# A change to a kernel

A Trainium2 kernel in raw Bass. Each change is traced through the code before it is run; then its result is given, and at the end why.

## The inputs

From the reference program:

~~~python
D_MODEL = 2048
BATCH = 1
SEQ = 256
DEPTH = 1
CHUNK = 64
MEM_LEN = 256
FOX_HEADS = 8
FOX_HEAD_DIM = 128
FOX_WIDTH = FOX_HEADS * FOX_HEAD_DIM
LRU_WIDTH = 1024
LRU_BLOCKS = 8
LRU_BLOCK_DIM = LRU_WIDTH // LRU_BLOCKS
LRU_CONV = 4
LRU_C = 8.0
MEM_HEADS = 4
MEM_HEAD_DIM = 256
MEM_WIDTH = MEM_HEADS * MEM_HEAD_DIM
N_BRANCH = 3
BRANCH_WIDTH = 1024
FFN_HIDDEN = 5632
FFN_CONV = 3
Q_BLOCK = 128
EPS = 1e-6
IN_COLS = 3 * FOX_WIDTH + FOX_HEADS + 2 * LRU_WIDTH + MEM_WIDTH + N_BRANCH * D_MODEL
kernel_name = 'fox_rglru_mem_gated_hybrid'
_drawn_inputs = setup_inputs
def setup_inputs(seed: int = 0) -> dict:
    key = jax.random.key(seed)
    ks = jax.random.split(key, 26)
    L = DEPTH
    f32 = jnp.float32
    def nrm(k, shape, fan_in):
        return jax.random.normal(k, shape, f32) * (fan_in ** -0.5)
    def gain(k, shape):
        return 1.0 + 0.02 * jax.random.normal(k, shape, f32)
    def bias(k, shape):
        return 0.01 * jax.random.normal(k, shape, f32)
    a_c = jax.random.uniform(ks[13], (L, LRU_WIDTH), f32, minval=0.9, maxval=0.999)
    sig = a_c ** (1.0 / LRU_C)
    lru_lambda = jnp.log(sig) - jnp.log1p(-sig)
    return {
        'x': jax.random.normal(ks[0], (BATCH, SEQ, D_MODEL), f32),
        'mem': jax.random.normal(ks[1], (BATCH, MEM_LEN, D_MODEL), f32),
        'g_mix': gain(ks[2], (L, D_MODEL)),
        'w_in': nrm(ks[3], (L, D_MODEL, IN_COLS), D_MODEL),
        'b_f': jax.random.uniform(ks[4], (L, FOX_HEADS), f32, minval=1.0, maxval=6.0),
        'g_q_fox': gain(ks[5], (L, FOX_HEAD_DIM)),
        'g_k_fox': gain(ks[6], (L, FOX_HEAD_DIM)),
        'w_lru_conv': nrm(ks[7], (L, LRU_CONV, LRU_WIDTH), LRU_CONV),
        'b_lru_conv': bias(ks[8], (L, LRU_WIDTH)),
        'w_rg_a': nrm(ks[9], (L, LRU_BLOCKS, LRU_BLOCK_DIM, LRU_BLOCK_DIM), LRU_BLOCK_DIM),
        'b_rg_a': bias(ks[10], (L, LRU_BLOCKS, LRU_BLOCK_DIM)),
        'w_rg_x': nrm(ks[11], (L, LRU_BLOCKS, LRU_BLOCK_DIM, LRU_BLOCK_DIM), LRU_BLOCK_DIM),
        'b_rg_x': bias(ks[12], (L, LRU_BLOCKS, LRU_BLOCK_DIM)),
        'lru_lambda': lru_lambda,
        'g_mem': gain(ks[14], (L, D_MODEL)),
        'w_mem_kv': nrm(ks[15], (L, D_MODEL, 2 * MEM_WIDTH), D_MODEL),
        'g_q_mem': gain(ks[16], (L, MEM_HEAD_DIM)),
        'g_k_mem': gain(ks[17], (L, MEM_HEAD_DIM)),
        'b_gate': bias(ks[18], (L, N_BRANCH, D_MODEL)),
        'w_branch': nrm(ks[19], (L, N_BRANCH, BRANCH_WIDTH, D_MODEL), BRANCH_WIDTH),
        'w_out': nrm(ks[20], (L, D_MODEL, D_MODEL), D_MODEL),
        'g_ffn': gain(ks[21], (L, D_MODEL)),
        'w_ffn_up': nrm(ks[22], (L, D_MODEL, 2 * FFN_HIDDEN), D_MODEL),
        'w_ffn_conv': nrm(ks[23], (L, FFN_CONV, 2 * FFN_HIDDEN), FFN_CONV),
        'b_ffn_conv': bias(ks[24], (L, 2 * FFN_HIDDEN)),
        'w_ffn_down': nrm(ks[25], (L, FFN_HIDDEN, D_MODEL), FFN_HIDDEN),
    }
def setup_inputs(seed=0):
    import zlib
    import numpy as np
    out = dict(_drawn_inputs(seed))
    spreads = {}
    factors = {'g_mix': 6.025,
     'g_q_fox': 8.0,
     'g_k_fox': 8.0,
     'b_lru_conv': 4.009,
     'b_rg_a': 50.786,
     'b_rg_x': 40.59,
     'g_mem': 8.0,
     'g_q_mem': 8.0,
     'g_k_mem': 8.0,
     'b_gate': 31.368,
     'g_ffn': 12.454,
     'b_ffn_conv': 25.305}
    for name, (base, spread) in spreads.items():
        noise = np.random.default_rng([zlib.crc32(name.encode()), seed]).standard_normal(out[name].shape)
        drawn = base * np.exp(spread * noise) if base else spread * noise
        out[name] = jnp.asarray(drawn.astype(out[name].dtype))
    for name, factor in factors.items():
        out[name] = (out[name] * factor).astype(out[name].dtype)
    return out
~~~

## The kernel

This version passes the check below. Parts that the changes do not touch are left out, as marked.

~~~python
from contextlib import ExitStack
import numpy as np
import concourse.bass as bass
from concourse import mybir
ALU = mybir.AluOpType
ACT = mybir.ActivationFunctionType
F32 = mybir.dt.float32
F32R = mybir.dt.float32r
AX_X = mybir.AxisListType.X
P = 128
T = 256
D = 2048
KT = D // P
BW = 1024
BT = BW // P
FFN = 5632
FT = FFN // P
EPS = 1e-6
UK, UC = 4, 256
SLOTS = 4
GELU_C, GELU_S = 0.044715, float(np.sqrt(2.0 / np.pi))
MASKED = -1e30
HR = 40
CW = P + T
COL_Q, COL_K, COL_V, COL_FF = 0, BW, 2 * BW, 3 * BW
COL_LX = 3 * BW + 8
COL_LG, COL_MQ, COL_GATE = COL_LX + BW, COL_LX + 2 * BW, COL_LX + 3 * BW
PHASES = [("mv", 1, 2, 8, 512), ("mk", 1, 2, 8, 512), ("mq", 1, 2, 8, 512), ("lru", 4, 2, 4, 256), ("v", 1, 2, 8, 512),
          ("kq", 1, 4, 8, 512)]
for _q in range(4):
    PHASES += [(f"gate{_q}", 3, 2, 4, 256), (f"branch{_q}", 3, 2, 2, 256)]
PHASES += [("out", 1, 4, KT // 2, 512), ("up", FT // 2, 2, 4, 256), ("down", 1, 4, FT // 2, 512)]
NG = {_name: _ng for _name, _, _ng, _, _ in PHASES}
WIDE = {_name for _name, _, _, _, _cols in PHASES if _cols == 512}
U0, G0 = {}, {}
GROUPS = []
_u = 0
for _name, _n, _ng, _per, _ in PHASES:
    U0[_name], G0[_name] = _u, len(GROUPS)
    for _i in range(_n):
        for _w in range(_ng):
            GROUPS.append((_name, _i, _w, (_ng * (_per - 1) + _w) if _name == "mv" else _u + _per - 1))
            _u += _per
U_ALL = _u
PAR = {}
_c = 0
for _name, _n in [("g_mem", KT), ("g_mix", KT), ("g_ffn", KT), ("b_gate", 3 * KT), ("w_fconv", 3 * 2 * FT),
                  ("b_fconv", 2 * FT), ("w_lconv", 4 * BT), ("b_lconv", BT), ("b_a", BT), ("b_x", BT),
                  ("lam", BT), ("g_q", 1), ("g_k", 1), ("g_qm", 2), ("g_km", 2), ("b_f", 1)]:
    PAR[_name] = _c
    _c += _n
N_PAR = _c
def _attention(masked):
    by_head = lambda *steps: [f"{step}{h}" for h in range(2) for step in steps]
    return {
        "pe": ["scores", "transposes", "values"],
        "act": by_head("exp") + ["weights_copied", "y_hi"],
        "dve": by_head(*(["masked"] if masked else []), "row_max") + by_head("row_inv", "weights") + ["y_lo"],
        "pool": [],
    }
NORMED = [("mk", 0), ("mk", 1), ("mq", 0), ("mq", 1), ("kq", 0), ("kq", 1), ("kq", 2), ("kq", 3)]
NORM_GROUP = [G0[_name] + _w for _name, _w in NORMED]
KINDS = [
    ("mem", 2, _attention(False)),
    ("lru", 4, {
        "pe": ["gates"],
        "act": ["gelu_square", "gate_tanh", "exps", "gelu_tanh", "root", "y_hi"],
        "dve": ["log_a", "ix", "decay_sq", "u", "scan", "gelu", "y", "y_lo"],
        "pool": ["gelu_poly", "gelu_cube", "a_sq"],
    }),
    ("decay", 1, {
        "pe": ["logits"],
        "act": ["exp", "ln"],
        "dve": ["x_low", "w_low", "z_high", "z", "abs", "one_plus", "is_one", "minus_one", "inverse", "ratio", "ratio1",
                "log1p", "log_f", "c", "bias0", "bias1"],
        "pool": [],
    }),
    ("fox", 4, _attention(True)),
]
LEN = {k: {e: len(s) for e, s in steps.items()} for k, _, steps in KINDS}
STEP = {k: {e: {n: j + 1 for j, n in enumerate(s)} for e, s in steps.items()} for k, _, steps in KINDS}
BASE, _sum = {}, {"pe": 0, "act": 0, "dve": 1, "pool": 0}
for _k, _n, _ in KINDS:
    BASE[_k] = dict(_sum)
    for _e in _sum:
        _sum[_e] += _n * LEN[_k][_e]
SIDE_ALL = dict(_sum)
def side_count(kind, m, engine, step):
    return m * LEN[kind][engine] + (BASE[kind][engine] + (STEP[kind][engine][step] if step else 0))
def at(const, i, coef):
    return const if i is None else i * coef + const
def hybrid_layer_kernel(nc, xT, x_rows, memT, first_data, par, shapes_const, w_units, w_ff, w_rg, out):
    with ExitStack() as ctx:
        KB = 1024
        SB0 = 16512
        TOP = 212856
        def sb(name, shape, offset, dt=F32):
            return nc.alloc_sbuf_tensor_at(name, shape, dt, offset=SB0 + int(offset))
        def sem(name):
            return ctx.enter_context(nc.semaphore(name))
        W = sb("W", [P, SLOTS, UK, 2, UC], 0, F32R)
# ... lines 102 to 115 stand in the diff
                       for offsets in ((18, 20), (22, 0))]
# ... lines 117 to 123 stand in the diff
        ff_w = sb("ff_w", [P, KT, HR], T0, F32R)
        mem_v = sb("mem_v", [P, 2, BW], G_0)
        def attention_buffers(tag, bases):
            return {n: sb(f"{tag}_{n}", shape, base) for (n, shape), base in zip(
                [("kT", [P, BT, T]), ("qT", [P, BT, T]), ("S", [P, 2, 2, T]), ("PT", [P, 2, 2, T])], bases)}
        att = {"mem": attention_buffers("mem", [(96 + o) * KB for o in (0, 8, 16, 20)]),
               "fox": attention_buffers("fox", [M0 + o * KB for o in (0, 8, 16, 20)])}
        causal = lambda t: t.rearrange("p h a t -> p h (a t)")[:, :, 0:CW]
        v_all = sb("v_all", [P, 2, BW], M0 + 24 * KB)
        normed = sb("normed", [P, 2, 2 * UC], G_0 + 12 * KB)
        square = {"mem": sb("mem_square", [P, 2, 2 * UC], 120 * KB), "fox": sb("fox_square", [P, 2, 2 * UC], 108 * KB)}
        lx_pad = sb("lx_pad", [P, 2, 3 + T], M0)
        _o = M0 + 2080
        lru = {}
        for n in ["lg", "rg", "xr", "ra", "a", "aa", "tn", "ix", "hs", "gg"]:
            shape = [P, 2, 2, P] if n == "rg" else [P, 2, T]
            lru[n] = sb(f"lru_{n}", shape, _o)
            _o += 2 * KB
        dec = {n: sb(f"dec_{n}", [8, T], G_0 + (12 + j) * KB) for j, n in enumerate(["z", "e", "u", "r"])}
        dec_l = sb("dec_l", [8, T], T0 + 2 * KB + 512)
        c_rows = nc.dram_tensor("c_rows", (8, T), F32, kind="Internal").ap()
        c_all = sb("c_all", [P, 8, T], 96 * KB)
        key_bias = sb("key_bias", [P, 8, CW], G_0)
        gates = sb("gates", [P, 3, 2, 2, T], G_0)
        acc = sb("acc", [P, 2, 2, T], G_0 + 12 * KB)
# ... lines 149 to 159 stand in the diff
            next_free[0] += -(-4 * int(np.prod(shape[1:])) // 32) * 32
            return t
        par_sb = const_sb("par_sb", [P, N_PAR])
        ident = const_sb("ident", [P, P])
        rows_sel = const_sb("rows_sel", [P, 10])
        mask = const_sb("mask", [P, CW])
        ones = const_sb("ones", [P, P])
        half_bg = const_sb("half_bg", [P, 3 * KT])
        half_ba = const_sb("half_ba", [P, BT])
        half_bx = const_sb("half_bx", [P, BT])
        ls4 = const_sb("ls4", [P, BT])
        rstd_tok = const_sb("rstd_tok", [P, 2])
        head_ss = const_sb("head_ss", [P, 2, 4])
        head_rms = const_sb("head_rms", [P, 2, 4])
        mem_eps = const_sb("mem_eps", [P, 2])
        gk_s = const_sb("gk_s", [P, 1])
        gkm_s = const_sb("gkm_s", [P, 2])
        stat = const_sb("stat", [P, 3, 4])
        eps = const_sb("eps", [P, 4])
        ss2 = const_sb("ss2", [P, 2, 4])
        ss2_all = const_sb("ss2_all", [P, 2])
        lam_t = {n: sb(f"lam_{n}", [P, BT], G_0 + 11 * KB + 32 * j) for j, n in enumerate(["t", "e", "u", "m", "d", "l"])}
        assert next_free[0] <= TOP, next_free[0]
        psG = ctx.enter_context(nc.psum_tensor("psG", [P, 4, 512], F32))
        psM = ctx.enter_context(nc.psum_tensor("psM", [P, 4, 512], F32))
        raw_full = [sem(f"raw_full{s}") for s in range(SLOTS)]
        first_copied, first_hi, first_lo = sem("first_copied"), sem("first_hi"), sem("first_lo")
        first_in = [sem(f"first_in{c}") for c in range(3)]
        hi_done, lo_done = sem("hi_done"), sem("lo_done")
        pe_units = sem("pe_units")
        low_copied, evac_done = sem("low_copied"), sem("evac_done")
        side = {e: sem(f"side_{e}") for e in ("pe", "act", "dve", "pool")}
        mem_in = [sem(f"mem_in{c}") for c in range(4)]
        x_in = [sem(f"x_in{c}") for c in range(4)]
        gain_in, par_in, const_in, ff_in, rg_in = sem("gain_in"), sem("par_in"), sem("const_in"), sem("ff_in"), sem("rg_in")
        setup, ones_set, sum_step = sem("setup"), sem("ones_set"), {n: sem(f"sum_step_{n}") for n in ("mem", "x")}
        act_warm = sem("act_warm")
        sq_done = {n: sem(f"sq_done_{n}") for n in ("mem", "x")}
        summed = {n: sem(f"summed_{n}") for n in ("mem", "x")}
        mem_ss, mem_eps_set, mem_root, mem_rstd = sem("mem_ss"), sem("mem_eps_set"), sem("mem_root"), sem("mem_rstd")
        head_squares, head_root, head_inverse, turned, turned_out = \
            sem("head_squares"), sem("head_root"), sem("head_inverse"), sem("turned"), sem("turned_out")
        ss_done, rstd_done = sem("ss_done"), sem("rstd_done")
        x_scaled = sem("x_scaled")
        memX_hi, memX_lo, xX_hi, xX_lo = sem("memX_hi"), sem("memX_lo"), sem("xX_hi"), sem("xX_lo")
        ff_hi, ff_lo = sem("ff_hi"), sem("ff_lo")
        lam_act, lam_dve = sem("lam_act"), sem("lam_dve")
        c_out, c_in = sem("c_out"), sem("c_in")
        lru_conv0, lru_taps = sem("lru_conv0"), sem("lru_taps")
        gate_ready = sem("gate_ready")
        gated, acc_added, merged_hi, merged_lo = sem("gated"), sem("acc_added"), sem("merged_hi"), sem("merged_lo")
        x_tok_in = sem("x_tok_in")
        x2_turned, x2_sq, x2_sum, x2_diag, x2_ss, root_done = \
            sem("x2_turned"), sem("x2_sq"), sem("x2_sum"), sem("x2_diag"), sem("x2_ss"), sem("root_done")
        h2_hi, h2_lo, up_scaled = sem("h2_hi"), sem("h2_lo"), sem("up_scaled")
        conv0, tap1, tap0, gelu_done = sem("conv0"), sem("tap1"), sem("tap0"), sem("gelu_done")
        prod_done, hidden_hi, hidden_lo = sem("prod_done"), sem("hidden_hi"), sem("hidden_lo")
        first_half, out_done = sem("first_half"), sem("out_done")
        out_stored, last_stored = sem("out_stored"), sem("last_stored")
        def p1(name, j, n=1):
            return par_sb[:, bass.ds(j + PAR[name], n)]
        out_rows = out.rearrange("(t p) d -> p t d", p=P)
        def columns(w):
            return slice(w * 512, (w + 1) * 512)
        def turned_x2(k):
            return psM[:, 2 * (k // 4 % 2) + k % 4 // 2, k % 2 * T:(k % 2 + 1) * T]
        def is_zero(m):
            return isinstance(m, int) and m == 0
        def f32(ap):
            return ap.bitcast(F32)
        QUARTER0, QUARTER_UNITS = U0["gate0"], U0["gate1"] - U0["gate0"]
        QUARTER_GROUPS = G0["gate1"] - G0["gate0"]
        quarter_groups = {last + 4 - QUARTER0: (ph[:-1], i, w, g - G0["gate0"])
                          for g, (ph, i, w, last) in enumerate(GROUPS) if ph in ("gate0", "branch0")}
        block = ctx.enter_context(nc.Block())
        @block.sync
        def _(sp):
            def load(u):
                if u >= 2 + SLOTS:
                    sp.wait_ge(lo_done, u - 3)
                sp.dma_start(raw[:, u % SLOTS], w_units[u].rearrange("p (k c) -> p k c", k=UK)).then_inc(raw_full[u % SLOTS], 16)
            for c in range(3):
                sp.dma_start(first_raw[c], first_data[:, c]).then_inc(first_in[c], 16)
            def mem_tiles(c):
                sp.dma_start(mem_raw[:, 4 * c - 2:4 * c + 2], memT[:, 4 * c:4 * c + 4]).then_inc(mem_in[c], 16)
# ... lines 245 to 253 left out
            sp.dma_start(par_sb[:, KT:], par[:, KT:]).then_inc(par_in, 16)
            for c in range(4):
# ... lines 256 to 258 left out
                sp.dma_start(xs[:, 4 * c:4 * c + 4], xT[:, 4 * c:4 * c + 4]).then_inc(x_in[c], 16)
# ... lines 260 to 263 left out
            with sp.Fori(3, U_ALL // SLOTS) as i:
                for s in range(SLOTS):
                    sp.wait_ge(lo_done, i * SLOTS + (s - 3))
                    src = w_units[bass.ds(i * SLOTS + s, 1)].rearrange("a p (k c) -> p (a k) c", k=UK)
                    sp.dma_start(raw[:, s], src).then_inc(raw_full[s], 16)
            for t in range(2):
                sp.wait_ge(out_done, t + 1)
                sp.dma_start(out_rows[:, t, columns(3)], x_tok[:, t, columns(3)]).then_inc(last_stored, 16)
            sp.wait_ge(last_stored, 32)
        @block.tensor
        def _(pe):
            def mm(*a, **kw):
                return nc.tensor.matmul(*a, skip_group_check=True, **kw)
            def group(phase, i, w, operand, hooks, per=4, coef=8, ready=None,
# ... lines 278 to 282 left out
                last = per * UK - 1
                for n in range(per):
# ... lines 285 to 289 left out
                    for k in range(UK):
                        kt = n * UK + k
# ... lines 292 to 350 left out
            def attention_hooks(kind, m):
                A = att[kind]
                last_turn = {"mem": [2, 3], "fox": [5, 6, 7, 7]}[kind][m]
                own_turn = {"mem": [2, 3], "fox": [5, 5, 7, 7]}[kind][m]
# ... lines 355 to 370 left out
                def transposes():
                    pe.wait_ge(turned_out, last_turn + 1)
                    side_waits(dve=side_count(kind, m, "dve", "weights1"))
                    for h in range(2):
                        for kt in range(2):
                            for qt in range(2):
                                if kind == "mem":
                                    o = kt * T + qt * P
                                    ins = nc.tensor.transpose(psM[:, h, o:o + P], A["S"][:, h, qt, kt * P:kt * P + P], ident[:])
# ... lines 380 to 383 left out
                def values():
                    side_waits(act=side_count(kind, m, "act", "weights_copied"))
                    for h in range(2):
                        if kind == "mem":
# ... lines 388 to 409 left out
            def decay_hooks():
                def logits():
                    side_waits(dve=side_count("decay", 0, "dve", None), act=side_count("decay", 0, "act", None))
                    pe.wait_ge(ff_lo, 1)
                    for kt in range(KT):
                        ins = mm(psM[0:HR, 0, :], ff_w[:, kt], X[:, kt], start=kt == 0, stop=kt == KT - 1)
                    done(ins)
                return {1: logits}
            x_op = lambda kt: X[:, kt]
# ... lines 419 to 422 left out
            def mem_sums():
                pe.wait_ge(summed["mem"], 1)
# ... lines 425 to 444 left out
            wide_group("mq", 1, x_op, {1: turn(2), **attention_hooks("mem", 0)})
            plain("lru", None, {1: turn(3, act=side_count("mem", 0, "act", "weights_copied")), **attention_hooks("mem", 1)})
# ... lines 447 to 456 left out
            def quarter(q, first_gate):
# ... lines 458 to 462 left out
                with pe.Fori(0, 3) as n:
                    for w in range(2):
                        group("branch0", n, w,
                              lambda kt: Y[:, bass.ds(n, 1), kt].rearrange("p a h t -> p (a h) t"),
# ... lines 467 to 470 left out
            def turn_x2(w):
                def hook():
# ... lines 473 to 475 left out
                    for d in range(4):
                        for t in range(2):
                            k = 4 * w + d
                            ins = nc.tensor.transpose(turned_x2(k)[:, t * P:(t + 1) * P], x_tok[:, t, k * P:(k + 1) * P], ident[:])
# ... lines 480 to 492 left out
            with pe.Fori(1, FT // 2) as i:
                plain("up", i, {})
            hidden_op = lambda kt: hidden[:, kt]
            per = FT // 2
# ... lines 497 to 501 left out
            for t in range(2):
                for k in range(2):
                    x_hl = hidden_op(FT - 2 + k)
# ... lines 505 to 509 left out
        def build_hooks(table):
            where = {}
            starts = {"normed": [last + 1 for last in (GROUPS[g][3] for g in NORM_GROUP)],
                      "mem": [U0["mq"] + 8 * (m + 1) for m in range(2)],
# ... lines 514 to 523 left out
        def _(act):
# ... lines 525 to 530 left out
            def copy_low(g, last, i=None, coef=8, groups=2):
# ... lines 532 to 535 left out
                nc.scalar.activation(low[:, g % 2], psG[:, b:b + 2, T:], ACT.Copy).then_inc(low_copied, 1)
# ... lines 537 to 542 left out
            def norm_squares(kind, j):
# ... lines 544 to 547 left out
                squared = square["fox" if phase == "kq" else "mem"]
# ... lines 549 to 565 left out
            def turned_copied(kind, j):
# ... lines 567 to 572 left out
                else:
                    dst = att["mem"]["qT" if phase == "mq" else "kT"][:, 4 * w:4 * w + 4].rearrange("p (h d) t -> p h d t", d=2)
# ... lines 575 to 602 left out
            def attention_y(kind, m):
                if kind == "fox":
                    return Y[:, 0, 2 * m:2 * m + 2], psM[:, 2, :].rearrange("p (a t) -> p a t", a=2)
                return Y[:, 2, 4 * m:4 * m + 4], psM[:, 2:4, :].rearrange("p h (a t) -> p (h a) t", a=2)
# ... lines 607 to 611 left out
            def conv0_(kind, m):
# ... lines 613 to 615 left out
                for b in range(2):
                    ins = nc.scalar.activation(L["xr"][:, b], lx_pad[:, b, 3:], ACT.Identity,
                                               bias=p1("b_lconv", m * 2 + b), scale=p1("w_lconv", m * 2 + (3 * BT + b)))
# ... lines 619 to 640 left out
            def lru_hi(kind, m):
                wait(dve=side_count("lru", m, "dve", "y"))
                done(nc.scalar.activation(Y[:, 1, bass.ds(m * 2, 2), 0, :], L["hs"][:], ACT.Copy))
# ... lines 644 to 650 left out
            steps_at = {"normed": {3: [norm_squares], 5: [turned_copied]}, "mem": softmax, "fox": softmax,
# ... lines 652 to 654 left out
            def root_mean_square(dst, src):
                return nc.scalar.activation(dst, src, ACT.Sqrt, bias=eps[:, 0:1], scale=1.0 / D)
# ... lines 657 to 660 left out
            act.dma_start(par_sb[:, 0:KT], par[:, 0:KT]).then_inc(gain_in, 16)
# ... lines 662 to 664 left out
            def mem_hi(k):
                nc.scalar.activation(XM[:, k, 0, :], mem_raw[:, mem_slot(k)], ACT.Copy, scale=p1("g_mem", k)).then_inc(memX_hi, 1)
# ... lines 667 to 680 left out
            def start_steps(u):
# ... lines 682 to 689 left out
                if 9 <= u < 13:
# ... lines 691 to 693 left out
                    nc.scalar.activation(sq0["mem"][:, c], mem_raw[:, 4 * c:4 * c + 4], ACT.Square).then_inc(sq_done["mem"], 1)
                if 13 <= u < 17:
                    c = u - 13
                    act.wait_ge(x_in[c], 16)
                    nc.scalar.activation(sq0["x"][:, c], xs[:, 4 * c:4 * c + 4], ACT.Square).then_inc(sq_done["x"], 1)
# ... lines 699 to 713 left out
                if 26 <= u < 30:
                    c = u - 26
                    act.wait_ge(x_scaled, c + 1)
                    gained_hi(X, x_n, "g_mix", range(4 * c, 4 * c + 4)).then_inc(xX_hi, 1)
# ... lines 718 to 740 left out
            def quarter(q, first=False):
                for k in range(4, QUARTER_UNITS + 4):
# ... lines 743 to 750 left out
                    if group and kind == "gate":
                        act.wait_ge(evac_done, at(G0["gate0"] + n + 1, q, QUARTER_GROUPS))
                        for t in range(2):
                            ins = nc.scalar.activation(gates[:, i, w, t], gates[:, i, w, t], ACT.Tanh, scale=0.5,
                                                       bias=half_bg[:, bass.ds(q * 4 + (i * KT + 2 * w + t), 1)])
# ... lines 756 to 763 left out
            def x2_squares(w):
# ... lines 765 to 767 left out
                for t in range(2):
                    ins = nc.scalar.activation(sq2[:, t], x_tok[:, t, columns(w)], ACT.Square, accum_out=ss2[:, t, w:w + 1])
                ins.then_inc(x2_sq, 1)
            def x2_hi(w):
                act.wait_ge(x2_turned, w + 1)
                for k in range(4 * w, 4 * w + 4):
                    ins = nc.scalar.activation(X[:, k, 0, :], turned_x2(k), ACT.Copy, scale=p1("g_ffn", k))
# ... lines 775 to 782 left out
            def up_conv0(i, w):
                act.wait_ge(up_scaled, i * 2 + (w + 1))
                for t in range(2):
                    ins = nc.scalar.activation(up_c[w][:, t], up_pad[w][:, t, 2:], ACT.Identity,
                                               bias=p1("b_fconv", i * 2 + (w * FT + t)),
                                               scale=p1("w_fconv", i * 2 + (2 * 2 * FT + w * FT + t)))
                ins.then_inc(conv0, 1)
            def up_iteration(i, split_next, first=False):
# ... lines 791 to 797 left out
                if first:
                    act.wait_ge(x2_ss, 1)
                    root_mean_square(rstd2[:], psM[:, 0, 0:T]).then_inc(root_done, 1)
# ... lines 801 to 803 left out
                nc.scalar.activation(up_c[0][:], up_c[0][:], ACT.Gelu_apprx_tanh).then_inc(gelu_done, 1)
# ... lines 805 to 810 left out
                nc.scalar.activation(hidden[:, bass.ds(i * 2, 2), 0, :], up_c[1][:], ACT.Copy).then_inc(hidden_hi, 1)
            up_iteration(0, lambda k: split(U0["up"] + 8 + k), first=True)
            with act.Fori(1, FT // 2 - 1) as i:
                up_iteration(i, lambda k: split(U0["up"] + 8 + k, i))
            with act.Fori(FT // 2 - 1, FT // 2) as i:
# ... lines 816 to 819 left out
        def _(dve):
# ... lines 821 to 828 left out
            def add_low(g, dst, i=None, groups=2):
                dve.wait_ge(low_copied, at(g + 1 - wide_before(g), i, groups))
                b = 2 * (g % 2)
                V.tensor_tensor(dst, psG[:, b:b + 2, 0:T], low[:, g % 2], ALU.add).then_inc(evac_done, 1)
# ... lines 833 to 854 left out
            def row_max(kind, m):
                A = att[kind]
                wait(pe=side_count(kind, m, "pe", "scores"))
                if kind == "mem":
# ... lines 859 to 869 left out
            def weights(kind, m):
                A = att[kind]
                for h in range(2):
# ... lines 873 to 875 left out
                    for qt in range(2):
                        n = 2 * h + qt
                        S = A["S"][:, h, qt] if kind == "mem" else causal(A["S"])[:, h, slice(0, P) if qt == 0 else slice(P, CW)]
                        ins = V.tensor_scalar(S, S, stat[:, 2, n:n + 1], None, ALU.mult)
                    done(ins)
            def attention_lo(kind, m):
                wait(act=side_count(kind, m, "act", "y_hi"))
                if kind == "fox":
                    ys, src = Y[:, 0, 2 * m:2 * m + 2], psM[:, 2, :].rearrange("p (a t) -> p a t", a=2)
                else:
                    ys, src = Y[:, 2, 4 * m:4 * m + 4], psM[:, 2:4, :].rearrange("p h (a t) -> p (h a) t", a=2)
                done(V.tensor_tensor(ys[:, :, 1, :], src, f32(ys[:, :, 0, :]), ALU.subtract))
            L = lru
            def taps(kind, m):
                for n in (2, 1, 0):
# ... lines 891 to 894 left out
                    for b in range(2):
                        ins = V.scalar_tensor_tensor(L["xr"][:, b], lx_pad[:, b, n:n + T], p1("w_lconv", m * 2 + (n * BT + b)),
# ... lines 897 to 920 left out
            def lru_lo(kind, m):
                wait(act=side_count("lru", m, "act", "y_hi"))
                ys = Y[:, 1, bass.ds(m * 2, 2)]
# ... lines 924 to 959 left out
            def decay_bias0(kind, m):
# ... lines 961 to 963 left out
                done(V.tensor_tensor(key_bias[:, :, 0:P], rows, c_all[:, :, 0:P], ALU.subtract))
            def decay_bias1(kind, m):
                rows = mask[:, P:CW].rearrange("p (a t) -> p a t", a=1).to_broadcast([P, 8, T])
                done(V.tensor_tensor(key_bias[:, :, P:CW], rows, c_all[:], ALU.subtract))
            steps_at = {"normed": {3: [norm]}, "mem": {7: [row_max, weights], 11: [attention_lo]},
# ... lines 969 to 980 left out
            def mem_lo(k):
                dve.wait_ge(memX_hi, k + 1)
                V.scalar_tensor_tensor(XM[:, k, 1, :], mem_raw[:, mem_slot(k)], p1("g_mem", k), f32(XM[:, k, 0, :]), ALU.mult, ALU.subtract
# ... lines 984 to 1000 left out
            def start_steps(u):
# ... lines 1002 to 1005 left out
                for first, n in ((11, "mem"), (15, "x")):
                    sq, step = sq0[n], sum_step[n]
# ... lines 1008 to 1020 left out
                if u == 8:
# ... lines 1022 to 1024 left out
                    V.tensor_scalar(half_bg[:], p1("b_gate", 0, 3 * KT), 0.5, None, ALU.mult)
                    V.tensor_scalar(half_ba[:], p1("b_a", 0, BT), 0.5, None, ALU.mult)
                    V.tensor_scalar(half_bx[:], p1("b_x", 0, BT), 0.5, None, ALU.mult).then_inc(setup, 1)
                    V.scalar_tensor_tensor(lt["t"][:], p1("lam", 0, BT), -1.0, p1("lam", 0, BT), ALU.mult, ALU.max).then_inc(lam_dve, 1)
# ... lines 1029 to 1042 left out
                if u == 36:
# ... lines 1044 to 1051 left out
                    V.scalar_tensor_tensor(lt["d"][:], p1("lam", 0, BT), 0.0, lt["e"][:], ALU.min, ALU.subtract).then_inc(lam_dve, 1)
                    dve.wait_ge(lam_dve, 9)
                    V.tensor_scalar(ls4[:], lt["d"][:], 4.0, None, ALU.mult).then_inc(side["dve"], 1)
                if u == 20:
                    dve.wait_ge(mem_root, 1)
                    V.tensor_scalar(mem_eps[:], psM[:, 2, 0:2], T * EPS / D, T * EPS * EPS, ALU.mult, ALU.add).then_inc(mem_eps_set, 1)
# ... lines 1058 to 1061 left out
                if 25 <= u < 29:
                    c = u - 25
                    dve.wait_ge(rstd_done, 1)
                    V.tensor_tensor(x_n[:, 4 * c:4 * c + 4], xs[:, 4 * c:4 * c + 4],
                                    rstd_x[:].to_broadcast([P, 4, T]), ALU.mult).then_inc(x_scaled, 1)
                if 26 <= u < 30:
                    c = u - 26
                    dve.wait_ge(xX_hi, c + 1)
                    gained_lo(X, x_n, "g_mix", range(4 * c, 4 * c + 4)).then_inc(xX_lo, 1)
# ... lines 1071 to 1138 left out
            def x2_add(w):
# ... lines 1140 to 1143 left out
                tiles = x_tok[:, :, columns(w)]
                V.tensor_tensor(tiles, psG[:, b:b + 2, :], tiles, ALU.add).then_inc(evac_done, 1)
            def x2_lo(w):
                for k in range(4 * w, 4 * w + 4):
                    if k % 2 == 0:
                        dve.wait_ge(h2_hi, k // 2 + 1)
                    ins = V.scalar_tensor_tensor(X[:, k, 1, :], turned_x2(k), p1("g_ffn", k), f32(X[:, k, 0, :]),
# ... lines 1151 to 1165 left out
            for w in range(2):
                ins = V.memset(up_pad[w][:, :, 0:2], 0.0)
            ins.then_inc(setup, 1)
            dve.wait_ge(setup, 3)
            def up_scale(i, w):
                dve.wait_ge(evac_done, at(G0["up"] + w + 1, i, 2))
                V.tensor_tensor(up_pad[w][:, :, 2:], up_pad[w][:, :, 2:], rstd2.rearrange("p (a t) -> p a t", a=1).to_broadcast([P, 2, T]),
                                ALU.mult).then_inc(up_scaled, 1)
            def up_taps(i, w):
                for n, s_from, s_to in ((1, conv0, tap1), (0, tap1, tap0)):
                    dve.wait_ge(s_from, i * 2 + (w + 1))
                    for t in range(2):
                        ins = V.scalar_tensor_tensor(up_c[w][:, t], up_pad[w][:, t, n:n + T],
                                                     p1("w_fconv", i * 2 + (n * 2 * FT + w * FT + t)),
                                                     up_c[w][:, t], ALU.mult, ALU.add)
                    ins.then_inc(s_to, 1)
            def up_iteration(i, split_next, first=False):
# ... lines 1183 to 1189 left out
                add_low(G0["up"], up_pad[0][:, :, 2:], i)
                split(U + 7, i)
                if first:
                    dve.wait_ge(root_done, 2)
                    V.reciprocal(rstd2[:], rstd2[:]).then_inc(rstd_done, 1)
# ... lines 1195 to 1199 left out
                add_low(G0["up"] + 1, up_pad[1][:, :, 2:], i)
# ... lines 1201 to 1205 left out
                V.tensor_tensor(up_c[1][:], up_c[0][:], up_c[1][:], ALU.mult).then_inc(prod_done, 1)
                dve.wait_ge(hidden_hi, i + 1)
                hs = hidden[:, bass.ds(i * 2, 2)]
                V.tensor_tensor(hs[:, :, 1, :], up_c[1][:], f32(hs[:, :, 0, :]), ALU.subtract).then_inc(hidden_lo, 1)
            up_iteration(0, lambda k: split(U0["up"] + 8 + k), first=True)
            with dve.Fori(1, FT // 2 - 1) as i:
                up_iteration(i, lambda k: split(U0["up"] + 8 + k, i))
            with dve.Fori(FT // 2 - 1, FT // 2) as i:
                up_iteration(i, lambda k: split(U0["down"] + k))
            for w in range(4):
                per = FT // 2
                for u in range(U0["down"] + per * w + 4, U0["down"] + per * (w + 1) + 4):
                    if u == U0["down"] + per * (w + 1) + 3 and w < 3:
                        dve.wait_ge(pe_units, u - 3)
                        b = 2 * (w % 2)
                        tiles = x_tok[:, :, columns(w)]
# ... lines 1222 to 1224 left out
            for t in range(2):
                dve.wait_ge(first_half, 1) if t == 0 else dve.wait_ge(pe_units, U_ALL)
                tiles = x_tok[:, t, columns(3)]
                V.tensor_tensor(tiles, psG[:, 2 + t, :], tiles, ALU.add).then_inc(out_done, 1)
        @block.gpsimd
        def _(pool):
# ... lines 1231 to 1257 left out
            G.dma_start(c_all[:], c_rows.rearrange("(a h) t -> a h t", a=1).to_broadcast([P, 8, T])).then_inc(c_in, 16)
            pool.wait_ge(x_scaled, 4)
            G.dma_start(x_tok[:], x_rows).then_inc(x_tok_in, 16)
            for w in range(3):
                pool.wait_ge(evac_done, G0["down"] + w + 1)
                G.dma_start(out_rows[:, :, columns(w)], x_tok[:, :, columns(w)]).then_inc(out_stored, 16)
# ... lines 1264 to 1268 left out
def _unit_sources():
    sources = []
    for phase, i, w, last in GROUPS:
        per, cols = next((per, cols) for name, _, _, per, cols in PHASES if name == phase)
        q = int(phase[-1]) if phase[:-1] in ("gate", "branch") else 0
        steps = UK * UC // cols
        stride = 2 if phase == "mv" else 1
        for k in range(per):
# ... lines 1277 to 1281 left out
            elif phase[:-1] == "gate":
                src, col = "w_in", COL_GATE + i * D + q * 2 * UC + w * UC
# ... lines 1284 to 1301 left out
def _tokens_last(x):
    return np.ascontiguousarray(x.T.reshape(KT, P, T).transpose(1, 0, 2))
def _columns(v):
    return np.reshape(v, (-1, P)).T
def kernel(x, mem, g_mix, w_in, b_f, g_q_fox, g_k_fox, w_lru_conv, b_lru_conv, w_rg_a, b_rg_a, w_rg_x, b_rg_x,
# ... lines 1307 to 1323 left out
    weights = {"w_in": A(w_in)[0], "w_mem_kv": A(w_mem_kv)[0], "w_branch": A(w_branch)[0].reshape(3 * BW, D),
               "w_out": A(w_out)[0], "w_up": A(w_ffn_up)[0], "w_down": A(w_ffn_down)[0]}
    ff = weights["w_in"][:, COL_FF:COL_FF + 8].reshape(KT, P, 8).transpose(1, 0, 2)
    memT = _tokens_last(A(mem)[0])
# ... lines 1328 to 1333 left out
    arrays = {
        "xT": _tokens_last(A(x)[0]), "x_rows": np.ascontiguousarray(A(x)[0].reshape(2, P, D).transpose(1, 0, 2)), "memT": memT, "first_data": first_data, "par": par,
# ... lines 1336 to 1340 left out
    args.append(nc.dram_tensor("out", (T, D), F32, kind="ExternalOutput").ap())
# ... lines 1342 to 1344 left out
~~~

## The check

Each version is built for the chip and then run in the instruction-level simulator with its race detector on. The run must end, and the outputs must be finite and agree with the reference within bounds. A version can fail by a data race, a semaphore race, a deadlock, NaN or inf, wrong values, a read of memory that it has not written, or a refusal by the build. The simulator fills memory that was never written with NaN and refuses most reads of bytes that still belong to an earlier tile.

## Change 1, to the kernel above

~~~diff
--- before.py
+++ after.py
@@ -102,14 +102,14 @@
         raw = sb("raw", [P, SLOTS, UK, UC], 32 * KB)
         def wide_before(g):
             return sum(name in WIDE for name, _, _, _ in GROUPS[:g])
-        X = sb("X", [P, KT, 2, T], 48 * KB, F32R)
-        xs = sb("xs", [P, KT, T], 80 * KB)
-        x_tok = sb("x_tok", [P, 2, D], 80 * KB)
-        Y = sb("Y", [P, 3, BT, 2, T], 96 * KB, F32R)
-        M0, G_0, T0 = 144 * KB, 176 * KB, 192 * KB
+        X = sb("X", [P, KT, 2 * T + 4], 48 * KB, F32R)[:, :, 0:2 * T].rearrange("p k (a t) -> p k a t", a=2)
+        xs = sb("xs", [P, KT, T], 80 * KB + 256)
+        x_tok = sb("x_tok", [P, 2, D], 80 * KB + 256)
+        Y = sb("Y", [P, 3, BT, 2 * T + 4], 96 * KB + 256, F32R)[:, :, :, 0:2 * T].rearrange("p n k (a t) -> p n k a t", a=2)
+        M0, G_0, T0 = 144 * KB + 1024, 176 * KB + 1024, 192 * KB + 1024
         XM = sb("XM", [P, KT, 2, T], M0, F32R)
         merged = sb("merged", [P, KT, 2, T], M0, F32R)
-        first_area = sb("mem_raw", [P, 24 * T], 94 * KB)
+        first_area = sb("mem_raw", [P, 24 * T], 94 * KB + 256)
         mem_raw = first_area[:, 2 * T:18 * T].rearrange("p (k t) -> p k t", t=T)
         first_raw = [first_area[:, 16 * T:20 * T], first_area[:, 20 * T:24 * T], first_area[:, 0:4 * T]]
         unit_halves = [[first_area[:, o * T:(o + 2) * T].rearrange("p (k c) -> p k c", k=2) for o in offsets]
@@ -117,7 +117,7 @@
         def mem_slot(kt):
             return (kt + 14) % KT
         x_n = sb("x_n", [P, KT, T], 128 * KB)
-        sq0 = {"mem": sb("sq_mem", [P, 4, UK, T], 64 * KB), "x": sb("sq_x", [P, 4, UK, T], 112 * KB)}
+        sq0 = {"mem": sb("sq_mem", [P, 4, UK, T], 64 * KB), "x": sb("sq_x", [P, 4, UK, T], 112 * KB + 256)}
         sum1 = sb("sum1", [P, 2, T], G_0 + 12 * KB)
         rstd_x = sb("rstd_x", [P, 1, T], G_0 + 8 * KB)
         ff_raw = sb("ff_raw", [P, KT, 8], G_0 + 10 * KB)
@@ -149,11 +149,11 @@
         yd = sb("yd", [P, 2, T], T0 + 64)
         sq2 = sb("sq2", [P, 2, 512], G_0)
         diag2 = sb("diag2", [P, 2, P], G_0 + 4 * KB)
-        rstd2 = sb("rstd2", [P, T], T0 + 5 * KB)
-        hidden = sb("hidden", [P, FT, 2, T], 96 * KB, F32R)
-        up_pad = {w: sb(f"up_pad{w}", [P, 2, 2 + T], 184 * KB + w * 2080) for w in range(2)}
-        up_c = {w: sb(f"up_c{w}", [P, 2, T], 184 * KB + 4160 + w * 2048) for w in range(2)}
-        low = sb("low", [P, 2, 2, T], T0 + 6 * KB)
+        rstd2 = sb("rstd2", [P, T], T0 + 4 * KB)
+        hidden = sb("hidden", [P, FT, 2 * T + 4], 96 * KB + 256, F32R)[:, :, 0:2 * T].rearrange("p k (a t) -> p k a t", a=2)
+        up_pad = {w: sb(f"up_pad{w}", [P, 2, 2 + T], 185 * KB + w * 2080) for w in range(2)}
+        up_c = {w: sb(f"up_c{w}", [P, 2, T], 185 * KB + 4160 + w * 2048) for w in range(2)}
+        low = sb("low", [P, 2, 2, T], T0 + 5 * KB)
         next_free = [202 * KB]
         def const_sb(name, shape):
             t = sb(name, shape, next_free[0])
~~~

### Trace

1. The diff in order, with byte offsets relative to `SB0`:
 - `X`: each `kt` row grows from 2048 to 2064 bytes and is viewed through a slice and a rearrange.
 - `xs`, `x_tok`: base moves from 80 KB to 80 KB+256.
 - `Y`: rows of 2064 bytes, base 96 KB+256.
 - `M0`, `G_0`, `T0`: each up by 1024.
 - `mem_raw` (`first_area`): base 94 KB+256.
 - `sq_x`: base 112 KB+256. `x_n` (128 KB) and `sq_mem` (64 KB) keep theirs.
 - `rstd2`: T0+4 KB. `low`: T0+5 KB.
 - `hidden`: rows of 2064 bytes, base 96 KB+256. `up_pad` and `up_c`: from 185 KB.
 - No semaphore, PSUM bank or loop changes. Not in the diff: the mem attention buffers `(96 + o) * KB`, `mem_square` 120 KB, `fox_square` 108 KB, `c_all` 96 KB.

2. Ends of the enlarged tensors.
 - `X`: 16*2064 = 33024 bytes, so 48 KB to 80 KB+256, exactly where `xs` starts.
 - `xs` and `x_tok`: 16 KB each, 80 KB+256 to 96 KB+256, where `Y` starts.
 - `Y`: 24*2064 = 49536 = 48 KB+384, ending at 144 KB+640, below `M0` = 145 KB.
 - `XM`: 145 to 177 KB = `G_0`. `G_0` plus 16 KB is 193 KB = `T0`.
 These chain without overlap.

3. Upper region. `ff_w` takes 16*40*4 = 2560 bytes at `T0`. `dec_l` starts at T0+2560 and ends at T0+3584. `rstd2` is 197 to 198 KB and `low` is 198 to 202 KB, the absolute places they had before (192+5 and 192+6). `next_free` is still 202 KB, so the constants and the `TOP` assertion see no change.

4. FFN region. `hidden` is 44*2064 = 90816 = 88 KB+704, ending at 184 KB+960, below 185 KB. `up_pad` entries take 2*258*4 = 2064 in strides of 2080. `up_c` ends at 185 KB+8256 = T0+64, where `yd` begins, as before. The 1 KB shift is consistent.

5. Operand form. `X[:, kt]` is still `[P, 2, T]` and contiguous over 512 elements, since the 4 pad elements fall after each row. Does `Y[:, bass.ds(n, 1), kt].rearrange("p a h t -> p (a h) t")` stay expressible? It merges a size-1 dim with `h`, whose step stays T. The partition comes from dim 0. Starts such as 2064*kt are multiples of 4, as the Trainium skill's SBUF page requires for fp32. The pad elements are never read through the view.

6. `sq_mem` against `X`. Row 7 of `X` spans 14448 to 16496 past 48 KB, and `sq_mem` begins at 16384, so 112 bytes now overlap. Can `X[:, 7]` be written while the squares are live? `sq_mem` is written at u 9 to 12 and summed from u 11 on DVE. `X` tiles 4 to 7 are written at u=27 behind `act.wait_ge(x_scaled, c + 1)`, and DVE increments `x_scaled` from u=25 on, after those sums. That wait orders it.

7. `sq_x` against `x_n`. `sq_x` now ends at 128 KB+256 and `x_n` starts at 128 KB: 256 bytes shared. DVE writes `x_n` only after `dve.wait_ge(rstd_done, 1)`. The norm's value depends on the sum over every `sq_x` chunk, so reads and writes of `sq_x` lie before it. Harmless on the printed lines.

8. `first_area`, 94 KB+256 to 118 KB+256, still shares exactly 2 KB with the tail of `xs`. `mem_raw` is 96 KB+256 to 112 KB+256, just short of `sq_x`. All three moved by the same 256.

9. The unmoved buffers at 96 KB. `xs` and `x_tok` formerly ended at 96 KB exactly. Their last 256 bytes now lie in 96 KB to 96 KB+256. For `xs` this is tile 15, tokens 192 to 255. For `x_tok` it is t=1, columns 1984 to 2047. The same bytes are `mem_kT[:, 0, 0:64]` and `c_all[:, 0, 0:64]`.

10. `mem_kT` against `xs`. The first `mk` group ends at unit 23, so `turned_copied` falls near u = 24+5 = 29. DVE reads the last tiles of `xs` at u=28 for `x_n`. ACT also waits for `x_scaled` 4 at u=29. Whether that wait precedes the copy is in left-out lines, so this pair stays undecided.

11. `c_all` against `x_tok`. The Pool queue holds, in order:
 - `G.dma_start(c_all[:], c_rows....to_broadcast([P, 8, T])).then_inc(c_in, 16)`
 - `pool.wait_ge(x_scaled, 4)`
 - `G.dma_start(x_tok[:], x_rows).then_inc(x_tok_in, 16)`
 Is there a wait on `c_in` between them? None is printed, and these are consecutive lines 1258 to 1260. `x_scaled` reaches 4 at u=28, long before the decay step (which follows mem and lru), so it holds nothing back. The second DMA issues while the first may be in flight, and both write 96 KB to 96 KB+256 on all partitions.

12. Could queue order save it? The Trainium skill's DMA page says descriptors of one queue may finish their writes out of order, that nothing orders DMAs across the 16 engines, and that only the completion semaphore orders two DMAs. So this is a write-write race. Before the change `x_tok` ended where `c_all` began, so no wait was needed.

13. Readers of the shared bytes. DVE's `decay_bias0` takes `c_all[:, :, 0:P]` and `decay_bias1` takes `c_all[:]`, both including head 0, tokens 0 to 63. These reads have no tie to `x_tok_in`, so the `x_tok` DMA also races with them. If `x_tok` lands last before the reads, head 0's key bias receives raw `x` values. If `c_all` lands last, the residual in columns 1984 to 2047 of rows 128 to 255 is wrong. One of the two values is always lost, but the unordered pair is met first.

14. Remaining aliases. `mem_square` at 120 to 124 KB lies inside `sq_x` and `Y[:, 1]`, as before. `fox_square`, 108 to 112 KB, lies in the tail of `Y[:, 0]`, which now ends at 112 KB+384. Some row boundaries shift by tens or hundreds of bytes, and the deciding fox lines are left out.

15. Weighing. No space or legality fault appears, and semaphore counts are untouched, so a refusal or a hang is unlikely. The overlap of `x_tok`'s tail with `c_all` exists on every schedule, with two back-to-back DMAs into the same bytes and no completion wait between. The expected first failure is a data race at the `x_tok` load; wrong values would only follow behind it.

Verdict before the run: it fails with a data race (chance of passing: 4 in 100).

### Result

The version failed with a data race.

~~~text
RaceCondition: Single-core race (core 0)
WRITE(x_tok_53) without proper synchronization with prior op WRITE(c_all_94) that updates c_in to 16, but this WRITE only waited on c_in >= 0. Both are SDMA packets (numbered per (queue, engine) ring, over the whole run, in the order their producers registered them): prior is packets on SWDGE queue 0 (qPoolDynamic) engines 0,1,2,3,4,5,6,7,8,9,10,11,12,13,14,15 (#9 on engine 0); current is packets on SWDGE queue 0 (qPoolDynamic) engines 0,1,2,3,4,5,6,7,8,9,10,11,12,13,14,15 (#10 on engine 0): same ring (engine 0), but no packet from #9 up to (not including) #10 carries DMB or WB, and a bit on t [cut]
Prior Instruction I-8664 :  PL DMACopy wait:S[c_out]>=16 out=[dt.float32@c_all_94_set:[[2048, 128], [1, 2048]]] in=[dt.float32@c_rows_set:[[0, 128], [1, 2048]]] queue=qPoolDynamic mode=Copy oob_is_err=True cce_op=AluOpType.bypass single_packet=False ant_dge_precooked=False  update:S[c_in]+=16
Current Instruction I-8666 :  PL DMACopy wait:S[x_scaled]>=4 out=[dt.float32@x_tok_53_set:[[4096, 128], [1, 4096]]] in=[dt.float32@x_rows_set:[[4096, 128], [1, 4096]]] queue=qPoolDynamic mode=Copy oob_is_err=True cce_op=AluOpType.bypass single_packet=False ant_dge_precooked=False  update:S[x_tok_in]+=16
~~~

## Trying a fix

Step 11 found this pair: the message's prior write `c_all_94` (I-8664) and current write `x_tok_53` (I-8666), where the second waits on `x_scaled`, not `c_in`. Its tail is cut. The same slip leaves `mem_kT` under the tail of `xs`, as step 10 noted. The repair moves the stationary neighbours by the same 256 bytes.

~~~diff
--- before.py
+++ after.py
@@ -127,10 +127,10 @@
             return {n: sb(f"{tag}_{n}", shape, base) for (n, shape), base in zip(
                 [("kT", [P, BT, T]), ("qT", [P, BT, T]), ("S", [P, 2, 2, T]), ("PT", [P, 2, 2, T])], bases)}
-        att = {"mem": attention_buffers("mem", [(96 + o) * KB for o in (0, 8, 16, 20)]),
+        att = {"mem": attention_buffers("mem", [(96 + o) * KB + 256 for o in (0, 8, 16, 20)]),
                "fox": attention_buffers("fox", [M0 + o * KB for o in (0, 8, 16, 20)])}
         causal = lambda t: t.rearrange("p h a t -> p h (a t)")[:, :, 0:CW]
         v_all = sb("v_all", [P, 2, BW], M0 + 24 * KB)
         normed = sb("normed", [P, 2, 2 * UC], G_0 + 12 * KB)
-        square = {"mem": sb("mem_square", [P, 2, 2 * UC], 120 * KB), "fox": sb("fox_square", [P, 2, 2 * UC], 108 * KB)}
+        square = {"mem": sb("mem_square", [P, 2, 2 * UC], 120 * KB + 256), "fox": sb("fox_square", [P, 2, 2 * UC], 108 * KB)}
         lx_pad = sb("lx_pad", [P, 2, 3 + T], M0)
         _o = M0 + 2080
@@ -143,5 +143,5 @@
         dec_l = sb("dec_l", [8, T], T0 + 2 * KB + 512)
         c_rows = nc.dram_tensor("c_rows", (8, T), F32, kind="Internal").ap()
-        c_all = sb("c_all", [P, 8, T], 96 * KB)
+        c_all = sb("c_all", [P, 8, T], 96 * KB + 256)
         key_bias = sb("key_bias", [P, 8, CW], G_0)
         gates = sb("gates", [P, 3, 2, 2, T], G_0)
~~~

`x_tok` and `xs` now end where `c_all` and `mem_kT` begin, so the reported write pair and the bias reads share no bytes with the load. The mem `PT` ends at 120 KB+256, where `mem_square` begins, and that ends below `x_n`. No count changes. The remaining risk is the padded `Y` rows, which overlap `fox_square` and the mem buffers at shifted rows; the printed step orders appear to cover them. Chance of passing: 86 in 100.

The patched version passed the check.

The pass confirms that disjoint bytes end the reported fault (simulator only, not a chip). The patch cures it, adds no wait, and gives up no part of the change. The moves of the mem buffers and `mem_square` were not tested alone, so their need is unproven. That the step orders cover the `Y` aliases rests partly on left-out lines. No other place is shown to need mending; `fox_square` stayed at `108 * KB`.

## Why change 1 failed

The rule is on the Trainium skill's DMA page: sharing a queue or engine does not order the writes of two DMAs, so where they share bytes the second should be issued after a wait, direct or through another semaphore, that follows the first one's full completion count. Before the change no wait was needed, because the two destinations only touched at 96 KB.

For these two DMAs disjoint bytes need no ordering, so restoring them is a cure. A chip can be harmed by the unpatched version as well: either write may land last, and `decay_bias0` and `decay_bias1` read those bytes (not run).

The trace in hindsight. The forecast before the first run was right; steps 9, 11 and 12 decided it. One statement in step 13 is false: "One of the two values is always lost". If the `x_tok` write lands after both `decay_bias` reads, `c_all` was read intact and `x_tok` is intact too. The reader race in that step, whose missing tie to `x_tok_in` rests partly on left-out lines, goes away with the same move of `c_all`.

Step 10 left `mem_kT` against `xs` open, resting on left-out lines. The patched version removes that overlap, so its pass does not say whether the pair was ordered. Step 14 left the fox aliases undecided; they stand unchanged in the patched version, which passes.

To carry over. When a base or row size moves in a hand-placed SBUF map, recompute each end against every buffer whose offset was not moved, and for each new overlap in which at least one access writes, look for a wait that orders the two. Where the first access is a DMA write, a wait that follows its full completion count, directly or through another semaphore, serves; a shared queue does not order the writes.
